# Loading the last sample block's value pages into a freed key slot of the attention page ring

A Trainium2 kernel in raw Bass, reviewed for correctness before it was run.

## The reference

~~~python
import math
import jax, jax.numpy as jnp
from jax import lax
import numpy as np
D_MODEL = 2048
BATCH = 1
SEQ = 256
DEPTH = 2
DEC_BATCH = 8
DEC_SEQ = 8
PAST_LEN = 2048
PAGE_SIZE = 128
N_A_LAYERS = DEPTH // 2
N_B_LAYERS = DEPTH - N_A_LAYERS
HEAD_SIZE_A = 64
N_HEADS_A = D_MODEL // HEAD_SIZE_A
D_DECAY_LORA = max(32, int(round(1.8 * math.sqrt(D_MODEL) / 32)) * 32)
D_AAA_LORA = max(32, int(round(1.8 * math.sqrt(D_MODEL) / 32)) * 32)
HEAD_DIM_B = 128
N_HEADS_B = D_MODEL // HEAD_DIM_B
Q_BLOCK = 128
RMS_EPS = 1e-6
LNX_EPS = 64e-5
kernel_name = "rwkv7_yoco_stickbreaking_step"
def _rmsnorm(x, g):
    xf = x.astype(jnp.float32)
    y = xf * lax.rsqrt(jnp.mean(xf * xf, axis=-1, keepdims=True) + RMS_EPS)
    return (y * g.astype(jnp.float32)).astype(x.dtype)
def _wkv7_scan(S0, r, w, k, v, kk, a):
    def step(S, inp):
        r_t, w_t, k_t, v_t, kk_t, a_t = inp
        sa = jnp.einsum("bhvk,bhk->bhv", S, -kk_t)
        S = (S * w_t[:, :, None, :] + sa[..., None] * (kk_t * a_t)[:, :, None, :]
             + v_t[..., None] * k_t[:, :, None, :])
        o_t = jnp.einsum("bhvk,bhk->bhv", S, r_t)
        return S, o_t
    seq = tuple(jnp.moveaxis(t, 1, 0) for t in (r, w, k, v, kk, a))
    S, o = lax.scan(step, S0, seq)
    return jnp.moveaxis(o, 0, 1), S
def _rwkv7_mix(h, shift_prev, S0, mu, w_rkvg, w0, w1, w2, a0, a1, a2,
               k_k, k_a, r_k, lnx_g, lnx_b, w_o):
    B, T, D = h.shape
    f32 = jnp.float32
    H, N = N_HEADS_A, HEAD_SIZE_A
    h_prev = jnp.concatenate([shift_prev[:, None, :].astype(h.dtype), h[:, :-1]], axis=1)
    xs = h[None] + (h_prev - h)[None] * mu[:, None, None, :].astype(h.dtype)
    r, k, v, g = jnp.einsum("pbtd,pde->pbte", xs[:4], w_rkvg)
    w_raw = -jax.nn.softplus(-(w0 + jnp.tanh(xs[4] @ w1) @ w2).astype(f32)) - 0.5
    decay = jnp.exp(-jnp.exp(w_raw))
    a = jax.nn.sigmoid((a0 + (xs[5] @ a1) @ a2).astype(f32))
    heads = lambda t: t.astype(f32).reshape(B, T, H, N)
    r, k, v, decay, a = heads(r), heads(k), heads(v), heads(decay), heads(a)
    kk = k * k_k.astype(f32).reshape(H, N)
    kk = kk / jnp.maximum(jnp.sqrt(jnp.sum(kk * kk, axis=-1, keepdims=True)), 1e-12)
    k = k * (1.0 + (a - 1.0) * k_a.astype(f32).reshape(H, N))
    o, S = _wkv7_scan(S0.astype(f32), r, decay, k, v, kk, a)
    mean = jnp.mean(o, axis=-1, keepdims=True)
    var = jnp.mean(jnp.square(o - mean), axis=-1, keepdims=True)
    o = ((o - mean) * lax.rsqrt(var + LNX_EPS) * lnx_g.astype(f32).reshape(H, N)
         + lnx_b.astype(f32).reshape(H, N))
    o = o + jnp.sum(r * k * r_k.astype(f32), axis=-1, keepdims=True) * v
    o = o.reshape(B, T, D).astype(h.dtype) * jax.nn.silu(g)
    return o @ w_o, h[:, -1], S.astype(S0.dtype)
def _shared_kv(h, kv_norm, w_kv):
    B, T, _ = h.shape
    k, v = jnp.split(_rmsnorm(h, kv_norm) @ w_kv, 2, axis=-1)
    return (k.reshape(B, T, N_HEADS_B, HEAD_DIM_B), v.reshape(B, T, N_HEADS_B, HEAD_DIM_B))
def _stick_breaking(q, k, v, q_pos, k_pos, logit_bias):
    f32 = jnp.float32
    B, Tq, H, d = q.shape
    qb_size = Q_BLOCK if Tq % Q_BLOCK == 0 else Tq
    nb = Tq // qb_size
    scale = 1.0 / math.sqrt(d)
    kf, vf = k.astype(f32), v.astype(f32)
    bias = logit_bias.astype(f32)[None, :, None, None]
    qb = jnp.moveaxis(q.reshape(B, nb, qb_size, H, d), 1, 0)
    pb = q_pos.reshape(nb, qb_size)
    def block(args):
        q_i, p_i = args
        z = jnp.einsum("bqhd,bkhd->bhqk", q_i.astype(f32), kf) * scale + bias
        mask = (k_pos[None, :] < p_i[:, None])[None, None]
        log_keep = jnp.where(mask, jax.nn.log_sigmoid(-z), 0.0)
        log_rest = lax.cumsum(log_keep, axis=3, reverse=True) - log_keep
        att = jnp.where(mask, jnp.exp(jax.nn.log_sigmoid(z) + log_rest), 0.0)
        return jnp.einsum("bhqk,bkhd->bqhd", att, vf)
    o = lax.map(block, (qb, pb))
    return jnp.moveaxis(o, 0, 1).reshape(B, Tq, H, d).astype(q.dtype)
def _sb_mix(h, k, v, q_pos, k_pos, w_qg, logit_bias, w_o):
    B, T, D = h.shape
    q, g = jnp.split(h @ w_qg, 2, axis=-1)
    o = _stick_breaking(q.reshape(B, T, N_HEADS_B, HEAD_DIM_B), k, v, q_pos, k_pos, logit_bias)
    return (o.reshape(B, T, D) * jax.nn.silu(g)) @ w_o
def setup_inputs(seed: int = 0) -> dict:
    key = jax.random.key(seed)
    ks = jax.random.split(key, 32)
    f32 = jnp.float32
    D = D_MODEL
    nrm = lambda i, shape: jax.random.normal(ks[i], shape, f32)
    n_pages = PAST_LEN // PAGE_SIZE
    n_used = DEC_BATCH * n_pages
    n_pool = n_used + max(1, n_used // 4)
    page_table = jax.random.permutation(ks[6], n_pool)[:n_used].reshape(DEC_BATCH, n_pages).astype(jnp.int32)
    return {
        "x_prompt": nrm(0, (BATCH, SEQ, D)),
        "x_sample": nrm(1, (DEC_BATCH, DEC_SEQ, D)),
        "state_shift": nrm(2, (N_A_LAYERS, DEC_BATCH, D)),
        "state_wkv": 0.1 * nrm(3, (N_A_LAYERS, DEC_BATCH, N_HEADS_A, HEAD_SIZE_A, HEAD_SIZE_A)),
        "cache_k": nrm(4, (n_pool, PAGE_SIZE, N_HEADS_B, HEAD_DIM_B)),
        "cache_v": nrm(5, (n_pool, PAGE_SIZE, N_HEADS_B, HEAD_DIM_B)),
        "page_table": page_table,
        "a_norm": 1.0 + 0.02 * nrm(7, (N_A_LAYERS, D)),
        "a_mu": jax.random.uniform(ks[8], (N_A_LAYERS, 6, D), f32),
        "a_w_rkvg": nrm(9, (N_A_LAYERS, 4, D, D)) * D ** -0.5,
        "a_w0": jax.random.uniform(ks[10], (N_A_LAYERS, D), f32, minval=-3.0, maxval=1.0),
        "a_w1": nrm(11, (N_A_LAYERS, D, D_DECAY_LORA)) * D ** -0.5,
        "a_w2": nrm(12, (N_A_LAYERS, D_DECAY_LORA, D)) * 0.1 * D_DECAY_LORA ** -0.5,
        "a_a0": 0.1 * nrm(13, (N_A_LAYERS, D)),
        "a_a1": nrm(14, (N_A_LAYERS, D, D_AAA_LORA)) * D ** -0.5,
        "a_a2": nrm(15, (N_A_LAYERS, D_AAA_LORA, D)) * 0.1 * D_AAA_LORA ** -0.5,
        "a_k_k": 0.85 + 0.05 * nrm(16, (N_A_LAYERS, D)),
        "a_k_a": 1.0 + 0.05 * nrm(17, (N_A_LAYERS, D)),
        "a_r_k": 0.1 * nrm(18, (N_A_LAYERS, N_HEADS_A, HEAD_SIZE_A)),
        "a_lnx_g": 1.0 + 0.02 * nrm(19, (N_A_LAYERS, D)),
        "a_lnx_b": 0.02 * nrm(20, (N_A_LAYERS, D)),
        "a_w_o": nrm(21, (N_A_LAYERS, D, D)) * D ** -0.5,
        "kv_norm": 1.0 + 0.02 * nrm(22, (D,)),
        "w_kv": nrm(23, (D, 2 * D)) * D ** -0.5,
        "b_norm": 1.0 + 0.02 * nrm(24, (N_B_LAYERS, D)),
        "b_w_qg": nrm(25, (N_B_LAYERS, D, 2 * D)) * D ** -0.5,
        "b_logit_bias": jax.random.uniform(ks[28], (N_B_LAYERS, N_HEADS_B), f32, minval=-10.0, maxval=-4.0),
        "b_w_o": nrm(26, (N_B_LAYERS, D, D)) * D ** -0.5,
        "final_norm": 1.0 + 0.02 * nrm(27, (D,)),
    }
def reference(x_prompt, x_sample, state_shift, state_wkv, cache_k, cache_v, page_table,
              a_norm, a_mu, a_w_rkvg, a_w0, a_w1, a_w2, a_a0, a_a1, a_a2, a_k_k, a_k_a,
              a_r_k, a_lnx_g, a_lnx_b, a_w_o, kv_norm, w_kv, b_norm, b_w_qg, b_logit_bias,
              b_w_o, final_norm):
    B, T, D = x_prompt.shape
    Bs, Ts, _ = x_sample.shape
    n_pages = page_table.shape[1]
    past_len = n_pages * cache_k.shape[1]
    pos_prompt = jnp.arange(T, dtype=jnp.int32)
    k_pos_sample = jnp.arange(past_len + Ts, dtype=jnp.int32)
    q_pos_sample = past_len + jnp.arange(Ts, dtype=jnp.int32)
    h_p, h_s = x_prompt, x_sample
    shift_p, wkv_p, shift_s, wkv_s = [], [], [], []
    k_p = v_p = k_s_new = v_s_new = k_s_all = v_s_all = None
    for i in range(DEPTH):
        if i < N_A_LAYERS:
            w_args = (a_mu[i], a_w_rkvg[i], a_w0[i], a_w1[i], a_w2[i], a_a0[i], a_a1[i], a_a2[i],
                      a_k_k[i], a_k_a[i], a_r_k[i], a_lnx_g[i], a_lnx_b[i], a_w_o[i])
            out_p, sh_p, S_p = _rwkv7_mix(_rmsnorm(h_p, a_norm[i]),
                                          jnp.zeros((B, D), x_prompt.dtype),
                                          jnp.zeros((B,) + state_wkv.shape[2:], state_wkv.dtype),
                                          *w_args)
            out_s, sh_s, S_s = _rwkv7_mix(_rmsnorm(h_s, a_norm[i]), state_shift[i], state_wkv[i],
                                          *w_args)
            h_p = h_p + out_p
            h_s = h_s + out_s
            shift_p.append(sh_p); wkv_p.append(S_p)
            shift_s.append(sh_s); wkv_s.append(S_s)
        else:
            if i == N_A_LAYERS:
                k_p, v_p = _shared_kv(h_p, kv_norm, w_kv)
                k_s_new, v_s_new = _shared_kv(h_s, kv_norm, w_kv)
                k_past = cache_k[page_table].reshape(Bs, past_len, N_HEADS_B, HEAD_DIM_B)
                v_past = cache_v[page_table].reshape(Bs, past_len, N_HEADS_B, HEAD_DIM_B)
                k_s_all = jnp.concatenate([k_past.astype(k_s_new.dtype), k_s_new], axis=1)
                v_s_all = jnp.concatenate([v_past.astype(v_s_new.dtype), v_s_new], axis=1)
            j = i - N_A_LAYERS
            h_p = h_p + _sb_mix(_rmsnorm(h_p, b_norm[j]), k_p, v_p, pos_prompt, pos_prompt,
                                b_w_qg[j], b_logit_bias[j], b_w_o[j])
            h_s = h_s + _sb_mix(_rmsnorm(h_s, b_norm[j]), k_s_all, v_s_all, q_pos_sample,
                                k_pos_sample, b_w_qg[j], b_logit_bias[j], b_w_o[j])
    y_prompt = _rmsnorm(h_p, final_norm)
    y_sample = _rmsnorm(h_s, final_norm)
    new_shift_prompt = jnp.stack(shift_p)
    new_wkv_prompt = jnp.stack(wkv_p)
    new_shift_sample = jnp.stack(shift_s)
    new_wkv_sample = jnp.stack(wkv_s)
    return (y_prompt, y_sample, new_shift_prompt, new_wkv_prompt, k_p, v_p,
            new_shift_sample, new_wkv_sample, k_s_new, v_s_new)
_drawn_inputs = setup_inputs
def setup_inputs(seed=0):
    import zlib
    import numpy as np
    out = dict(_drawn_inputs(seed))
    spreads = {}
    factors = {'a_w1': 5.793,
     'a_w2': 5.987,
     'a_k_k': 3.556,
     'a_lnx_g': 6.903,
     'a_lnx_b': 6.741,
     'kv_norm': 2.827,
     'b_norm': 8.0,
     'final_norm': 2.828}
    for name, (base, spread) in spreads.items():
        noise = np.random.default_rng([zlib.crc32(name.encode()), seed]).standard_normal(out[name].shape)
        drawn = base * np.exp(spread * noise) if base else spread * noise
        out[name] = __import__('jax').numpy.asarray(drawn.astype(out[name].dtype))
    for name, factor in factors.items():
        out[name] = (out[name] * factor).astype(out[name].dtype)
    return out
~~~

## The kernel before

This version passed the check below.

Parts that the change does not touch are left out, as marked.

~~~python
import math
from contextlib import ExitStack
import concourse.bass as bass
from concourse import mybir
F32 = mybir.dt.float32
F32R = mybir.dt.float32r
I32 = mybir.dt.int32
ALU = mybir.AluOpType
ACT = mybir.ActivationFunctionType
P = 128
D = 2048
NM = D // P
SEQ, NB, TS = 256, 8, 8
TOK = SEQ + NB * TS
LORA = 96
NHB, DH = 16, 128
PAGE, NPAGE = 128, 16
L = 64
NCH = SEQ // L
RMS_EPS, LNX_EPS = 1e-6, 64e-5
DECAY = math.exp(-0.5)
SCALE = 1.0 / math.sqrt(DH)
VECS = ["a_norm", "kv_norm", "b_norm", "final_norm", "mu0", "mu1", "mu2", "mu3", "mu4", "mu5",
        "w0", "a0", "k_k", "k_a", "r_k", "lnx_g", "lnx_b"]
VEC = {n: i for i, n in enumerate(VECS)}
PROJ = ["r", "k", "v", "g", "wo", "q", "kk", "kv", "g2", "bo"]
PB = {n: i for i, n in enumerate(PROJ)}
GATED = ("g", "g2")
RESIDUAL = ("wo", "bo")
SPILL = [n for n in PROJ if n not in RESIDUAL] + ["s", "a"]
SP_I = {n: i for i, n in enumerate(SPILL)}
QC = 4
GW = 512
LEAD = 4
class Core:
    pass
def weight_buffers(nc, ctx, c_):
    def sb(name, shape):
        return ctx.enter_context(nc.sbuf_tensor(c_.name(name), shape, F32))
# ... lines 40 to 42 left out
def x_buffers(nc, ctx, c_):
    c_.xhi = ctx.enter_context(nc.sbuf_tensor(c_.name("xhi"), [P, NM, TOK], F32R))
    c_.xlo = ctx.enter_context(nc.sbuf_tensor(c_.name("xlo"), [P, NM, TOK], F32R))
def weight_chunk(c_, n, grp, q):
    group = c_.W[n] if isinstance(grp, int) else c_.W[n][bass.ds(grp, 1)].rearrange("o q p k n -> (o q) p k n")
    return (group[grp] if isinstance(grp, int) else group)[q]
def load_group(c_, sp, n, grp, prior):
# ... lines 50 to 53 left out
def store_group(c_, sp, n, grp, g_all, spilled):
    sp.wait_ge(c_.evacuated, 4 * g_all + 4 + LEAD)
    dst = c_.spill[SP_I[PROJ[n]]].rearrange("m p t -> p m t")[:, bass.ds(4 * grp, 4), :]
    sp.dma_start(dst, c_.stage[:]).then_inc(c_.stored, 16)
def sp_projection(c_, sp, n, nxt, first_store, groups=4):
# ... lines 59 to 120 left out
def dve_evacuate(c_, dve, n, g_all, grp, tiles=range(4), banks=None):
# ... lines 122 to 124 left out
    for m in tiles:
        dve.wait_ge(c_.bank_full, 4 * g_all + m + 1)
        ps = (c_.psP if banks is None else banks)[:, m, 0:TOK]
        if name in RESIDUAL:
            r = c_.resT[:, bass.ds(4 * grp + m, 1), :].rearrange("p a t -> p (a t)")
            dve.tensor_tensor(r, ps, r, ALU.add).then_inc(c_.evacuated, 1)
            continue
# ... lines 132 to 222 left out
HS = 64
CH = NCH + 1
TILES = NM
ORDER = """
# ... lines 227 to 235 left out
AT = {x: k / len(ORDER) for k, x in enumerate(ORDER)}
# ... lines 237 to 247 left out
LAST_G = 4 * PB["wo"] - 1
FIRST_WO = 4 * PB["wo"]
# ... lines 250 to 273 left out
READ_BY = {"AB": ("v", "D", "FR", "KK"), "s4": ("v", "D4s", "s3"), "Vn": ("a", "Vn"), "Bn": ("a", "Bn"),
# ... lines 275 to 294 left out
class Stage:
    def __init__(self, nc, ctx, x):
        def marks(engine):
            return Marks(ctx.enter_context(nc.semaphore(f"rw_{x}{engine}")), steps_of(x, engine))
        self.t, self.v, self.a, self.g = (marks(e) for e in "tvag")
def mask_buffers(nc, ctx, c_):
    def sb(name, shape):
        return ctx.enter_context(nc.sbuf_tensor("rw_" + name, shape, F32))
    c_.masks = ctx.enter_context(nc.semaphore("rw_masks"))
# ... lines 304 to 358 left out
RSTART, ALONE, WOVEN = 23.0, 7.0, 11.8
PAIRED = 8
DOWNS, UPS = 2 * 4, 2 * NM
FIRST_DOWN, FIRST_UP = 8, 12
# ... lines 363 to 378 left out
def opening_and_mixing(nc, c_, a):
    with ExitStack() as ctx:
        def sb(name, shape, dt=F32):
            return ctx.enter_context(nc.sbuf_tensor(name, shape, dt))
        def sem(name):
            return ctx.enter_context(nc.semaphore(name))
        with ExitStack() as at_first:
            shT = at_first.enter_context(nc.sbuf_tensor("shT", [P, NM, NB], F32))
# ... lines 387 to 390 left out
        psX = ctx.enter_context(nc.psum_tensor("psX", [P, 4, 512], F32))
# ... lines 392 to 673 left out
def recurrence(nc, c_, a):
    with ExitStack() as ctx:
        def sem(name):
            return ctx.enter_context(nc.semaphore("rw_" + name))
        def sb(name, shape):
            return ctx.enter_context(nc.sbuf_tensor("rw_" + name, shape, F32))
        F, Q, R = (Stage(nc, ctx, x) for x in "FPR")
# ... lines 681 to 688 left out
        AR = [sb(f"AR{j}", [P, CH, 2, L]) for j in range(3)]
        PC, BONUS = ([sb(f"{x}{j}", [P, TOK]) for j in range(3)] for x in ("PC", "BONUS"))
        BZ, KZ = ([sb(f"{x}{j}", [P, CH, L]) for j in range(2)] for x in ("BZ", "KZ"))
        D, Dt, D2, D2t, D4t, W = (sb(x, [P, CH, L]) for x in ("D", "Dt", "D2", "D2t", "D4t", "W"))
        Yt, E, Et = (sb(x, [P, NCH, L]) for x in ("Yt", "E", "Et"))
        FR, KK = ([sb(f"{x}{j}", [P, NCH, 2, L]) for j in range(2)] for x in ("FR", "KK"))
# ... lines 695 to 697 left out
        ST, SA = ([sb(f"{x}{j}", [P, HS]) for j in range(NCH)] for x in ("ST", "SA"))
# ... lines 699 to 702 left out
        psF = ctx.enter_context(nc.psum_tensor("rw_psF", [P, 512], F32))
        psP = c_.psP
        psR = ctx.enter_context(nc.psum_tensor("rw_psR", [P, 3, 512], F32))
        banks_p, banks_r = Banks(psP, "P", 4), Banks(psR, "R", 3)
        s_in = {x: sem("in_" + x) for x in ins}
        v_in, s0_in = [sem(f"in_v{j}") for j in range(2)], [sem(f"s0_in{j}") for j in range(2)]
        wkv_stored, wkvp_stored, less_ready = sem("wkv_stored"), sem("wkvp_stored"), sem("less_ready")
        gate_exp, gate_ln = sem("gate_exp"), sem("gate_ln")
# ... lines 711 to 713 left out
        def loaded(eng, x, t):
            if x == "v":
                eng.wait_ge(v_in[t % 2], 16 * (t // 2 + 1))
            else:
                eng.wait_ge(s_in[x], 16 * (t + 1))
# ... lines 719 to 726 left out
        def _(sp):
            def spilled(x, t):
                return c_.spill[SP_I[x]][t]
            def load(x, t):
                if x == "v":
                    sp.dma_start(vin[t % 2][:], spilled(x, t)).then_inc(v_in[t % 2], 16)
                else:
                    sp.dma_start(ins[x][:], spilled(x, t)).then_inc(s_in[x], 16)
# ... lines 735 to 1380 left out
NT = 16 * (BO - WO + 1)
MASKED = -1e30
ZW = P + SEQ
KB = 2
NBLK = NPAGE // KB
BK = KB * PAGE
NEW = NB * TS
NK = NB * NBLK
KRING, VRING, HRING, GRING = 2, 3, 4, 6
SHARING = 2
AT_BIASQ, AT_LANES, AT_SETS = 0, 1, 5
AT_BIAS = AT_SETS + SHARING
AT_MASK = AT_BIAS + NHB
AT_NEW = AT_MASK + ZW
AT_COLS = AT_NEW + 2 * NEW - TS
AT_LATE = AT_COLS - AT_BIAS
# ... lines 1397 to 1400 left out
CHUNK, SHARED = 7.0, 11.8
FIRST_SHARED = 24
WINDOW = FIRST_SHARED * CHUNK
SAMPLE = WINDOW + 5.0
HEADS, HEAD = WINDOW + (first_chunk(BO) - FIRST_SHARED) * SHARED + 4.0, 8.7
NEWS, NEWLY = HEADS + 26.0, 13.5
BLOCK, BLOCK_WITH_HEADS = 13.4, 10.8
CATCHING_UP = 8.0
BLOCKS = (HEADS - SAMPLE) / BLOCK
ENDING = HEADS + BLOCK_WITH_HEADS * (NK + 1.8 - BLOCKS)
# ... lines 1411 to 1418 left out
def split_time(i):
    first = first_chunk(BO)
    if i == first:
        return max(block_time(NK - 1, 0.95), head_time(NHB - 1, 2.95))
    if i == first + 1:
        return block_time(NK - 1, 1.45)
    return chunk_time(i - 1) + 0.2
def low_time(i):
# ... lines 1427 to 1429 left out
def load_time(i):
    first = first_chunk(BO)
    if i == first:
        return max(block_time(NK - KRING - 1, 0.7), new_time(NB, 0.3), head_time(NHB - 1, 0.6))
    if first < i < first + 4:
        return block_time(NK - 2, 1.7) + 0.1 * (i - first)
    return low_time(i - 4) + 2.6 + 0.01 * (i % 4)
def unscaled_time(m):
# ... lines 1438 to 1440 left out
def evacuation_time(i, m):
    return chunk_time(i) + chunk_span(i) * (m + 1) / 4 + 0.3
def block_time(k, part=0.0):
    ahead = min(k + part, BLOCKS)
    return SAMPLE + BLOCK * ahead + BLOCK_WITH_HEADS * (k + part - ahead) - (CATCHING_UP if 1 <= k < BLOCKS - 1 else 0.0)
# ... lines 1446 to 1449 left out
def sample_ended(b):
    return block_time(NBLK * max(b, SHARING - 1) + NBLK - 1, 2.3)
def once_or_twice(u):
    return u + 1 + min(u + 1, SHARING)
def loads_of(k):
    return 32 * (k // 2 + 1 + min(k // 2 + 1, SHARING * NBLK // 2))
def combine_time(b):
    return max(sample_ended(b), new_time(b, 1.0)) + 1.0
def in_weights_place(nc):
    with ExitStack() as place:
        def sb(name, shape):
            return place.enter_context(nc.sbuf_tensor("at_" + name, shape, F32))
        kN, vS = sb("kN", [P, NHB, NEW]), sb("vS", [P, NHB, NEW])
        vnew = sb("vnew", [NEW, D])
        Q, K, V = ([sb(f"p_{x}{j}", [P, SEQ]) for j in range(HRING)] for x in "qkv")
# ... lines 1465 to 1470 left out
        G = [sb(f"p_g{j}", [P, SEQ]) for j in range(GRING)]
# ... lines 1472 to 1475 left out
def trunk(nc, c_, a):
    with ExitStack() as ctx:
        def sb(name, shape, dt=F32):
            return ctx.enter_context(nc.sbuf_tensor("at_" + name, shape, dt))
        def sem(name):
            return ctx.enter_context(nc.semaphore("at_" + name))
        kraw, vraw = sb("kraw", [P, KRING, KB, NHB, PAGE]), sb("vraw", [P, VRING, D])
        stage, xtmp, rs = sb("stage", [P, 4, TOK]), sb("xtmp", [P, 4, TOK]), sb("rs", [P, TOK])
        qS, gS, oN, oS = (sb(x, [P, NHB, NEW]) for x in ("qS", "gS", "oN", "oS"))
        qp = sb("qp", [P, 2, 4, 160])
        z, w = (sb(x, [P, 2, BK]) for x in ("z", "w"))
        st, osb = sb("st", [P, 2, KB, P]), sb("osb", [P, DH])
        pt = sb("pt", [1, NB * NPAGE], I32)
        biasQ = c_.consts[:, 3:4]
        bias_of = [c_.consts[:, 8 + u:9 + u] for u in range(SHARING)] + [biasQ] * (NB - SHARING)
        kN, vS, vnew, Q, K, V, late, z_n, w_n, qn, st_n, er, osn, zp, G, zadd, wp, rp, attT, vn, yp = c_.in_weights_place
        wraw, whi, wlo, psP = c_.wraw, c_.whi, c_.wlo, c_.psP
        bias, mask, new_mask = (late[:, x - AT_BIAS:y - AT_BIAS] for x, y in
                                ((AT_BIAS, AT_MASK), (AT_MASK, AT_NEW), (AT_NEW, AT_COLS)))
        psO, psS, psT, psM = (ctx.enter_context(nc.psum_tensor("at_ps" + x, [P, 512], F32)) for x in "OSTM")
        ps_fin = psM[:, 0:P]
        psA, psB, psE, psF = (psP[:, j] for j in range(4))
        pn_z, pn_turn, pn_fin, pn_er = psE[:, 0:NEW], psE[0:NEW, 64:192], psE[:, 192:320], psE[:, 320:448]
        k_in, v_in = [sem(f"k_in{j}") for j in range(2)], [sem(f"v_in{j}") for j in range(2)]
        pt_in, fixed_in, late_in, made = sem("pt_in"), sem("fixed_in"), sem("late_in"), sem("made")
        kn_ready, vs_in, gs_ready = sem("kn_ready"), sem("vs_in"), sem("gs_ready")
        pool_sq, pool_acc, act_sq, acc_ready, summed = (sem(x) for x in ("pool_sq", "pool_acc", "act_sq", "acc", "summed"))
        un_hi = sem("un_hi")
        qs_ready, sig_exp, sig_ln, sig_ready = (sem(x) for x in ("qs_ready", "sig_exp", "sig_ln", "sig_ready"))
        q_ready, scored, valued, z_ready = (sem(x) for x in ("q_ready", "scored", "valued", "z_ready"))
        abs_ready, exp_ready, ln_ready, sp_ready = (sem(x) for x in ("abs", "exp", "ln", "sp"))
        rc_ready, arg_ready, att_ready = (sem(x) for x in ("rc", "arg", "att"))
        att_turned, st_ready, laned = sem("att_turned"), sem("st"), sem("laned")
        o_copied, final_summed, final_out = sem("o_copied"), sem("final_summed"), sem("final_out")
        c_scaled, c_added, c_hi, c_low = (sem(x) for x in ("c_scaled", "c_added", "c_hi", "c_low"))
        n_q, n_vturned, n_vnew = sem("n_q"), sem("n_vturned"), sem("n_vnew")
        Nt, Na, Nv = (Marks(sem("new_" + x), names.split()) for x, names in
                       (("t", "scored turned valued spread picked"), ("a", "abs exp ln att er st"),
                        ("v", "z sp rc arg l0 l1 l2 l3 o gate")))
        p_q_in, p_k_in, p_v_in = ([sem(f"p_{x}_in{j}") for j in range(HRING)] for x in "qkv")
        p_g_in = [sem(f"p_g_in{j}") for j in range(GRING)]
        p_scored, p_vturned, p_turned, p_valued = (sem(x) for x in ("p_scored", "p_vturned", "p_turned", "p_valued"))
        p_zadd, p_z, p_sp, p_rc, p_arg, p_y = (sem(x) for x in ("p_zadd", "p_z", "p_sp", "p_rc", "p_arg", "p_y"))
        p_abs, p_exp, p_ln, p_vn, p_att, p_attT = (sem(x) for x in ("p_abs", "p_exp", "p_ln", "p_vn", "p_att", "p_attT"))
        p_hi, p_low = sem("p_hi"), sem("p_low")
        y_scaled, y_normed, y_stored = (sem(x) for x in ("y_scaled", "y_normed", "y_stored"))
        acc, sq = xtmp[:, 0], [xtmp[:, 1 + j] for j in range(3)]
        all_split = 4 * (GW0 + 20)
        heads_from = 4 * (GW0 + 20)
        banks_free = 4 * (GW0 + 20) + LEAD
        def spilled_before(n):
            return 16 * (16 + 4 * (n - QP)) + 1
        def times(h):
            return 16 * (h // HRING + 1)
        def lane(i):
            return c_.consts[:, 4 + i:5 + i]
        def by_head(x):
            return x.rearrange("p (h q) -> p h q", q=TS)
        def of_sequence(x, b):
            return x[:, :, TS * b:TS * b + TS]
        def padded(x):
            return x.rearrange("p j (i x) -> p j i x", x=40)[:, :, :, 0:TS]
        def by_group(b):
            return qS[:, :, TS * b:TS * b + TS].rearrange("p (j i) q -> p j i q", j=4)
        def ones(n):
            return c_.ones[:, 0:1].to_broadcast([P, n])
        def quarter(x, q):
            return x[:, 4 * q:4 * q + 4]
        block = ctx.enter_context(nc.Block())
        @block.sync
        def _(sp):
            def sample_part(x):
                return c_.spill[SP_I[x]].rearrange("m p t -> p m t")[:, :, SEQ:TOK]
            def page(b, k, pg):
                return sp.value_load(pt[0:1, bass.ds(NPAGE * b + KB * (NBLK - 1 - k % NBLK) + pg, 1)])
            def load_chunk(i):
                n, grp, q, g_all = parts(i)
                sp.wait_ge(c_.wlo_ready, 4 * GW0 + i - 3)
                if i == first_chunk(BO):
                    Nv.wait(sp, "gate", NB - 1)
                elif i == first_chunk(BO) + 2:
                    sp.wait_ge(p_z, NHB)
                    sp.wait_ge(p_vturned, NHB)
                sp.dma_start(wraw[:, q], weight_chunk(c_, n, grp, q)).then_inc(c_.w_in[q], 16)
            def load_key(k, pg):
                if k >= KRING:
                    sp.wait_ge(scored, k - KRING + 1)
                u = k // NBLK
                if u >= SHARING:
                    src = a["cache_k"][bass.ds(page(u, k, pg), 1), :, :, :].rearrange("o d h s -> (o d) h s")
                    sp.dma_start(kraw[:, k % KRING, pg], src).then_inc(k_in[k % 2], 16)
                    return
                for b in range(SHARING):
                    src = a["cache_k"][bass.ds(page(b, k, pg), 1), :, 8 * u:8 * u + 8, :].rearrange("o d h s -> (o d) h s")
                    sp.dma_start(kraw[:, k % KRING, b, 8 * pg:8 * pg + 8], src).then_inc(k_in[k % 2], 16)
            def load_value(k, pg):
                i = KB * k + pg
                if i >= VRING:
                    sp.wait_ge(valued, i - VRING + 1)
                u = k // NBLK
                if u >= SHARING:
                    src = a["cache_v"][bass.ds(page(u, k, pg), 1), :, :, :].rearrange("o s h d -> (o s) (h d)")
                    sp.dma_start(vraw[:, i % VRING], src).then_inc(v_in[k % 2], 16)
                    return
                for b in range(SHARING):
                    src = a["cache_v"][bass.ds(page(b, k, pg), 1), :, 8 * u:8 * u + 8, :].rearrange("o s h d -> (o s) (h d)")
                    sp.dma_start(vraw[:, i % VRING, D // 2 * b:D // 2 * b + D // 2], src).then_inc(v_in[k % 2], 16)
            def weights():
                for i in range(7, NT):
                    yield load_time(i)
                    load_chunk(i)
            def pages():
                for i in range(KRING * KB):
                    yield load_time(20) + 1.0 + 0.1 * i
                    load_key(i // KB, i % KB)
                for i in range(VRING):
                    yield load_time(21) + 0.1 * i
                    load_value(i // KB, i % KB)
                keys = [(block_time(k - KRING, 0.4) + 0.1 * pg, load_key, k, pg)
                        for k in range(KRING, NK) for pg in range(KB)]
                values = [(block_time((i - VRING) // KB, 1.6 + 0.2 * ((i - VRING) % KB)), load_value, i // KB, i % KB)
                          for i in range(VRING, KB * NK)]
                for t, load, k, pg in sorted(keys + values, key=lambda x: x[0]):
                    yield t
                    load(k, pg)
            def stores():
                for i in range(first_chunk(QP) + 3, first_chunk(BO), 4):
                    n, grp, q, g_all = parts(i)
                    yield evacuation_time(i, 3) + 3.0
                    sp.wait_ge(c_.evacuated, 4 * g_all + 4 + LEAD)
                    dst = c_.spill[SP_I[PROJ[n]]].rearrange("m p t -> p m t")[:, 4 * grp:4 * grp + 4, :]
                    sp.dma_start(dst, stage[:]).then_inc(c_.stored, 16)
            def news():
                yield low_time(first_chunk(BO) - 1) + 2.6
                sp.wait_ge(c_.wlo_ready, all_split)
                sp.wait_ge(c_.stored, spilled_before(G2))
                sp.dma_start(late[:], a["at_fixed"][:, AT_BIAS:AT_COLS]).then_inc(late_in, 16)
                sp.dma_start(vS[:], sample_part("kv")).then_inc(vs_in, 16)
            def heads():
                for h in range(NHB):
                    j = h % HRING
                    yield max(head_time(h, -2.6), low_time(first_chunk(BO) - 1) + 2.7)
                    if h >= HRING:
                        sp.wait_ge(p_scored, h - HRING + 1)
                        sp.wait_ge(p_vturned, h - HRING + 1)
                    sp.dma_start(Q[j][:], c_.spill[SP_I["q"]][h][:, 0:SEQ]).then_inc(p_q_in[j], 16)
                    sp.dma_start(K[j][:], c_.spill[SP_I["kk"]][h][:, 0:SEQ]).then_inc(p_k_in[j], 16)
                    sp.dma_start(V[j][:], c_.spill[SP_I["kv"]][h][:, 0:SEQ]).then_inc(p_v_in[j], 16)
            def gates():
                for h in range(NHB):
                    yield max(head_time(h, -1.2), HEADS + 22.0 if h >= 4 * 3 else HEADS - 1.0)
                    if h == 0:
                        sp.wait_ge(c_.bank_full, heads_from)
                    if h >= GRING:
                        sp.wait_ge(p_y, h - GRING + 1)
                    elif h % 4 == 0:
                        sp.wait_ge(c_.stored, spilled_before(G2) + 16 * (h // 4 + 1))
                    sp.dma_start(G[h % GRING][:], c_.spill[SP_I["g2"]][h][:, 0:SEQ]).then_inc(p_g_in[h % GRING], 16)
            sp.dma_start(pt[:], a["page_table"].rearrange("(o b) n -> o (b n)", o=1)).then_inc(pt_in, 16)
            sp.dma_start(c_.consts[:, 3:8 + SHARING], a["at_fixed"][:, AT_BIASQ:AT_BIAS]).then_inc(fixed_in, 16)
            sp.wait_ge(pt_in, 16)
            side_by_side(weights(), pages(), stores(), news(), heads(), gates())
            for m0, m1 in ((0, 4), (4, 8), (8, 12), (12, NM)):
                sp.wait_ge(y_normed, m1 // 4 + 3)
                sp.dma_start(a["o_y"][:, m0:m1], c_.resT[:, m0:m1]).then_inc(y_stored, 16)
            sp.wait_ge(y_stored, 64)
            sp.wait_ge(c_.stored, spilled_before(BO))
        @block.gpsimd
        def _(pool):
            pool.memset(qp[:], 0.0).then_inc(made, 1)
            def squares(n, j):
                for m in range(12):
                    yield evacuation_time(first_chunk(n) + 4 * (m // 4) + 3, m % 4) + 2.0
                    pool.wait_ge(c_.evacuated, 4 * 4 * n + m + 1 + LEAD)
                    r = c_.resT[:, m]
                    if m == 0:
                        pool.tensor_tensor(acc, r, r, ALU.mult).then_inc(pool_acc, 1)
                    else:
                        pool.wait_ge(pool_acc, 12 * j + m)
                        pool.tensor_tensor(sq[0], r, r, ALU.mult).then_inc(pool_sq, 1)
                        pool.wait_ge(pool_sq, 11 * j + m)
                        pool.tensor_tensor(acc, acc, sq[0], ALU.add).then_inc(pool_acc, 1)
            def queries():
                pool.wait_ge(made, 1)
                for u in range(NB):
                    yield SAMPLE - 3.0 if u == 0 else block_time(NBLK * (u - 1), 6.0 if u == 1 else 1.0)
                    if u < SHARING:
                        pool.wait_ge(qs_ready, 8 * u + 8)
# ... lines 1664 to 1666 left out
                        continue
                    pool.wait_ge(scored, NBLK * (u - 1))
                    pool.tensor_copy(padded(qp[:, u % 2]), by_group(u)).then_inc(q_ready, 1)
            def news():
# ... lines 1671 to 1674 left out
                for b in range(NB):
                    yield new_time(b, -0.6)
                    if b >= 2:
                        Nt.wait(pool, "scored", b - 2)
                    pool.tensor_copy(padded(qn[:, b % 2]), by_group(b)).then_inc(n_q, 1)
            def heads():
# ... lines 1681 to 1690 left out
        def _(act):
# ... lines 1692 to 1746 left out
            def sample():
                for k in range(NK):
                    yield block_time(k, 0.42)
                    z_, w_ = z[:, k % 2], w[:, k % 2]
                    act.wait_ge(z_ready, k + 1)
# ... lines 1752 to 1758 left out
                    act.activation(w_, w_, ACT.Ln, bias=c_.ones[:, 0:1]).then_inc(ln_ready, 1)
                    yield block_time(k, 0.8)
                    act.wait_ge(arg_ready, k + 1)
                    act.activation(z_, z_, ACT.Exp).then_inc(att_ready, 1)
            def turned():
                for k in range(NK):
                    yield block_time(k, 1.38)
                    act.wait_ge(att_turned, k + 1)
                    if k >= 2:
                        act.wait_ge(valued, KB * (k - 1))
                    act.activation(st[:, k % 2].rearrange("p t r -> p (t r)"), psT[:, 0:BK], ACT.Copy).then_inc(st_ready, 1)
            def combined():
# ... lines 1771 to 1851 left out
        def _(dve):
# ... lines 1853 to 1921 left out
            def sample():
                for k in range(NK):
                    z_, w_ = z[:, k % 2], w[:, k % 2]
                    yield block_time(k, 0.36)
                    dve.wait_ge(scored, k + 1)
                    if k == 0:
                        dve.wait_ge(fixed_in, 16)
                    if k >= 2:
                        dve.wait_ge(att_turned, k - 1)
                    dve.tensor_scalar(z_, psS[:, 0:BK], bias_of[k // NBLK], None, ALU.add).then_inc(z_ready, 1)
                    yield block_time(k, 0.55)
                    dve.wait_ge(ln_ready, k + 1)
                    dve.scalar_tensor_tensor(out=w_, in0=z_, scalar=0.0, in1=w_, op0=ALU.max,
                                             op1=ALU.add).then_inc(sp_ready, 1)
                    dve.wait_ge(sp_ready, k + 1)
                    dve.tensor_tensor_scan(out=w_[:, BK - 1::-1], data0=ones(BK), data1=w_[:, BK - 1::-1],
                                           initial=0.0 if k % NBLK == 0 else w[:, (k - 1) % 2, 0:1],
                                           op0=ALU.mult, op1=ALU.add).then_inc(rc_ready, 1)
                    dve.wait_ge(rc_ready, k + 1)
                    dve.tensor_tensor(z_, z_, w_, ALU.subtract).then_inc(arg_ready, 1)
            def finals():
                for b in range(NB):
                    yield block_time(NBLK * b + NBLK - 1, 1.9)
                    dve.wait_ge(valued, KB * NBLK * (b + 1))
                    if b:
                        dve.wait_ge(final_summed, b)
                    dve.tensor_scalar(osb[:], psO[:, 0:DH], lane(0), None, ALU.mult).then_inc(laned, 1)
                    for i in range(1, 4):
                        dve.wait_ge(laned, 3 * b + i)
                        dve.scalar_tensor_tensor(out=osb[:], in0=psO[:, DH * i:DH * i + DH], scalar=lane(i), in1=osb[:],
                                                 op0=ALU.mult, op1=ALU.add).then_inc(laned if i < 3 else o_copied, 1)
                    yield block_time(NBLK * b + NBLK - 1, 2.25)
                    dve.wait_ge(final_summed, b + 1)
                    if b >= SHARING:
# ... lines 1956 to 1973 left out
            def news():
                for b in range(NB):
                    yield new_time(b, 0.1)
                    Nt.wait(dve, "scored", b)
                    if b == 0:
                        dve.wait_ge(late_in, 16)
# ... lines 1980 to 2056 left out
        def _(pe):
# ... lines 2058 to 2092 left out
                    last = pe.matmul(out, wl, hi, start=False, stop=False)
                return last
            def products_of_last(pe, m):
                return products_of(pe, first_chunk(BO), m, TOK - TS, TOK)
            def early():
                i = first_chunk(BO)
                g_all = parts(i)[3]
                for m in range(4):
                    yield block_time(NK - 1, (1.46, 1.47, 2.1, 2.3)[m])
                    if m == 0:
                        pe.wait_ge(c_.wlo_ready, 4 * GW0 + i + 1)
                        pe.wait_ge(p_low, NHB)
                        pe.wait_ge(c_low, NB - 1)
                    elif m == 2:
                        Nv.wait(pe, "gate", NB - 1)
                    pe.wait_ge(c_.evacuated, 4 * g_all + m - 3 + LEAD)
                    products_of(pe, i, m, 0, TOK - TS)
            def norm(n, j):
                yield evacuation_time(first_chunk(n) + 15, 3) + (2.0 if j else 7.0)
                pe.wait_ge(acc_ready, 4 * (j + 1))
                if j:
                    pe.wait_ge(final_out, once_or_twice(NB - 1))
                pe.matmul(psM[:, 0:TOK], c_.ones[:], acc, start=True, stop=True).then_inc(summed, 1)
            def sample():
                for k in range(NK):
                    b = k // NBLK
                    yield block_time(k)
                    pe.wait_ge(k_in[k % 2], loads_of(k))
                    if k % NBLK == 0:
                        pe.wait_ge(q_ready, once_or_twice(b))
                    if k:
                        pe.wait_ge(z_ready, k)
                    for i in range(4):
                        for j in range(4):
                            keys = kraw[:, k % KRING, :, 4 * j + i, :]
                            if b < SHARING:
                                keys = kraw[:, k % KRING, j // 2].rearrange("p (t h) s -> p t h s", t=KB)[:, :, 4 * (j % 2) + i, :]
                            last = pe.matmul(psS[32 * j:32 * j + 32, 0:BK].rearrange("p (t s) -> p t s", t=KB),
                                             qp[:, b % 2, j, 32 * i:32 * i + 32], keys, start=(i == 0), stop=(i == 3))
                    last.then_inc(scored, 1)
            def turns():
                for k in range(NK):
                    b = k // NBLK
                    yield block_time(k, 1.3)
                    pe.wait_ge(att_ready, k + 1)
                    if k:
                        pe.wait_ge(st_ready, k)
                    for pg in range(KB):
                        last = pe.transpose(psT[:, pg * P:(pg + 1) * P], z[:, k % 2, pg * P:(pg + 1) * P], c_.ident[:])
                    last.then_inc(att_turned, 1)
                    yield block_time(k, 1.5)
                    pe.wait_ge(v_in[k % 2], loads_of(k))
                    pe.wait_ge(st_ready, k + 1)
                    if k % NBLK == 0 and b:
                        pe.wait_ge(o_copied, b)
                    for pg in range(KB):
                        for g in range(4):
                            last = pe.matmul(psO[32 * g:32 * g + 32, :], st[:, k % 2, pg, 32 * g:32 * g + 32],
                                             vraw[:, (KB * k + pg) % VRING, 512 * g:512 * g + 512],
                                             start=(k % NBLK == 0 and pg == 0),
                                             stop=(k % NBLK == NBLK - 1 and pg == KB - 1))
                        last.then_inc(valued, 1)
                    if k % NBLK == NBLK - 1:
                        yield block_time(k, 2.2)
                        pe.wait_ge(o_copied, b + 1)
                        if b == 0:
                            pe.wait_ge(c_.rs_ready, 2)
                        else:
                            pe.wait_ge(final_out, once_or_twice(b - 1))
                        pe.transpose(ps_fin, osb[:], c_.ident[:]).then_inc(final_summed, 1)
            def news():
                yield NEWS - 5.0
                pe.wait_ge(vs_in, 16)
                pe.wait_ge(c_.evacuated, banks_free)
                for h in range(NHB):
                    if h == 8:
                        pe.wait_ge(n_vnew, 2)
                    last = pe.transpose(psP[0:NEW, 2 + h // 4 % 2, P * (h % 4):P * (h % 4) + P], vS[:, h], c_.ident[:])
                    if h % 8 == 7:
                        last.then_inc(n_vturned, 1)
                for b in range(NB):
                    yield new_time(b)
                    pe.wait_ge(n_q, b + 1)
                    if b == 0:
                        pe.wait_ge(kn_ready, 1)
                        pe.wait_ge(n_vnew, 4)
                    else:
                        Nv.wait(pe, "gate", b - 1)
                    for i in range(4):
                        for j in range(4):
                            last = pe.matmul(pn_z[32 * j:32 * j + 32, :], qn[:, b % 2, j, 32 * i:32 * i + 32],
                                             kN[:, 4 * j + i, :], start=(i == 0), stop=(i == 3))
                    Nt.done(last, "scored")
                    yield new_time(b, 0.5)
                    Na.wait(pe, "att", b)
                    Nt.done(pe.transpose(pn_turn, z_n[:], c_.ident[:]), "turned")
                    yield new_time(b, 0.6)
                    Na.wait(pe, "st", b)
                    if b:
                        Nv.wait(pe, "l3", b - 1)
                    for g in range(4):
                        last = pe.matmul(psF[32 * g:32 * g + 32, :], st_n[:, 32 * g:32 * g + 32],
                                         vnew[:, 512 * g:512 * g + 512], start=True, stop=True)
                    Nt.done(last, "valued")
                    Na.wait(pe, "er", b)
                    Nt.done(pe.matmul(pn_er, er[:], c_.ident[:], start=True, stop=True), "spread")
                    yield new_time(b, 0.78)
                    Nv.wait(pe, "l3", b)
                    Nt.done(pe.transpose(pn_fin, osn[:], c_.ident[:]), "picked")
            def heads():
                for h in range(NHB):
                    j = h % HRING
                    yield head_time(h)
                    pe.wait_ge(p_q_in[j], times(h))
                    pe.wait_ge(p_k_in[j], times(h))
                    if h == 0:
                        pe.wait_ge(c_.evacuated, banks_free)
# ... lines 2210 to 2240 left out
def program(nc, a):
    c_ = Core()
    with ExitStack() as ctx:
        def sb(name, shape, dt=F32):
            return ctx.enter_context(nc.sbuf_tensor(name, shape, dt))
        def sem(name):
            return ctx.enter_context(nc.semaphore(name))
# ... lines 2248 to 2255 left out
        c_.spill = [a["o_" + x] if x in ("kk", "kv") else
                    nc.dram_tensor("spill_" + x, [NM, P, TOK], F32, kind="Internal").ap() for x in SPILL]
# ... lines 2258 to 2267 left out
        c_.psP = ctx.enter_context(nc.psum_tensor("psP", [P, 4, 512], F32))
# ... lines 2269 to 2281 left out
        with ExitStack() as cm:
            mask_buffers(nc, cm, c_)
            c_.stage = cm.enter_context(nc.sbuf_tensor("stage_a", [P, 4, TOK], F32))
            with ExitStack() as ch:
                weight_buffers(nc, ch, c_)
                c_.hT = ch.enter_context(nc.sbuf_tensor("hT", [P, NM, TOK], F32))
                c_.delta = ch.enter_context(nc.sbuf_tensor("delta", [P, NM, TOK], F32))
# ... lines 2289 to 2291 left out
OUTS = (("o_y", (P, NM, TOK)), ("o_shift", (P, NM, NB + 1)),
# ... lines 2293 to 2307 left out
def laid_out(inputs):
# ... lines 2309 to 2325 left out
    sets = np.stack([np.repeat(np.tile(bias[8 * u:8 * u + 8], 2), TS) for u in range(SHARING)], axis=1)
# ... lines 2327 to 2331 left out
    out["weights"] = np.stack([square[x].reshape(4, QC, P, 4, GW).transpose(3, 0, 2, 1, 4) for x in PROJ])
    for x in ("cache_v", "page_table"):
        out[x] = inputs[x]
    return out
def kernel(**inputs):
# ... lines 2337 to 2341 left out
    for name, value in laid_out(inputs).items():
        arrays["in_" + name] = np.ascontiguousarray(value)
        a[name] = nc.dram_tensor("in_" + name, arrays["in_" + name].shape,
                                 mybir.dt.from_np(arrays["in_" + name].dtype), kind="ExternalInput").ap()
    for name, shape in OUTS:
        a[name] = nc.dram_tensor(name, shape, F32, kind="ExternalOutput").ap()
# ... lines 2348 to 2360 left out
~~~

## The change

The last of the 64 sample blocks used to wait for slots of the three-deep value ring before its two value pages could load, which put those loads on the critical path at the end. No keys are fetched after block 63, so the key slot of block 62 is free once that block has been scored. The change loads the last block's two value pages there as soon as `scored` reaches NK-1. The value matmuls pick the right source through `values_of`.

~~~diff
--- before.py
+++ after.py
@@ -1538,8 +1538,13 @@
         def by_group(b):
             return qS[:, :, TS * b:TS * b + TS].rearrange("p (j i) q -> p j i q", j=4)
         def ones(n):
             return c_.ones[:, 0:1].to_broadcast([P, n])
+        def last_values(pg):
+            return kraw[:, (NK - 2) % KRING, pg].rearrange("p h s -> p (h s)")
+        def values_of(k, pg, g):
+            page = last_values(pg) if k == NK - 1 else vraw[:, (KB * k + pg) % VRING]
+            return page[:, 512 * g:512 * g + 512]
         def quarter(x, q):
             return x[:, 4 * q:4 * q + 4]
         block = ctx.enter_context(nc.Block())
         @block.sync
@@ -1569,11 +1574,16 @@
                     src = a["cache_k"][bass.ds(page(b, k, pg), 1), :, 8 * u:8 * u + 8, :].rearrange("o d h s -> (o d) h s")
                     sp.dma_start(kraw[:, k % KRING, b, 8 * pg:8 * pg + 8], src).then_inc(k_in[k % 2], 16)
             def load_value(k, pg):
                 i = KB * k + pg
+                u = k // NBLK
+                if k == NK - 1:
+                    sp.wait_ge(scored, NK - 1)
+                    src = a["cache_v"][bass.ds(page(u, k, pg), 1), :, :, :].rearrange("o s h d -> (o s) (h d)")
+                    sp.dma_start(last_values(pg), src).then_inc(v_in[k % 2], 16)
+                    return
                 if i >= VRING:
                     sp.wait_ge(valued, i - VRING + 1)
-                u = k // NBLK
                 if u >= SHARING:
                     src = a["cache_v"][bass.ds(page(u, k, pg), 1), :, :, :].rearrange("o s h d -> (o s) (h d)")
                     sp.dma_start(vraw[:, i % VRING], src).then_inc(v_in[k % 2], 16)
                     return
@@ -1593,9 +1603,10 @@
                     load_value(i // KB, i % KB)
                 keys = [(block_time(k - KRING, 0.4) + 0.1 * pg, load_key, k, pg)
                         for k in range(KRING, NK) for pg in range(KB)]
                 values = [(block_time((i - VRING) // KB, 1.6 + 0.2 * ((i - VRING) % KB)), load_value, i // KB, i % KB)
-                          for i in range(VRING, KB * NK)]
+                          for i in range(VRING, KB * (NK - 1))]
+                values += [(block_time(NK - 2, 0.45 + 0.1 * pg), load_value, NK - 1, pg) for pg in range(KB)]
                 for t, load, k, pg in sorted(keys + values, key=lambda x: x[0]):
                     yield t
                     load(k, pg)
             def stores():
@@ -2147,9 +2158,9 @@
                         pe.wait_ge(o_copied, b)
                     for pg in range(KB):
                         for g in range(4):
                             last = pe.matmul(psO[32 * g:32 * g + 32, :], st[:, k % 2, pg, 32 * g:32 * g + 32],
-                                             vraw[:, (KB * k + pg) % VRING, 512 * g:512 * g + 512],
+                                             values_of(k, pg, g),
                                              start=(k % NBLK == 0 and pg == 0),
                                              stop=(k % NBLK == NBLK - 1 and pg == KB - 1))
                         last.then_inc(valued, 1)
                     if k % NBLK == NBLK - 1:
~~~

## The check

The check is the build for the chip, then a run in the instruction-level simulator with its race detector on. The run must end, and the outputs must be finite and agree with the reference within bounds. The ways it can end:

A. it passes
B. a data race: two accesses to the same memory (SBUF, PSUM or DRAM) that nothing orders, a PSUM bank conflict among them
C. a semaphore race: a wait that different increments can meet, or an increment or clear that is not ordered with a wait and can change what the wait sees
D. deadlock or hang: instructions wait on each other for ever, whether the build finds the cycle, the simulator stops, or the run times out
E. NaN or inf turns up in an output or on the way
F. wrong values: finite, but they differ from the reference by more than the check allows
G. a read of memory that was never written or still holds another tile's data, or an access out of bounds
H. the build refuses the kernel: no space, an operand or instruction that the hardware rules do not allow, or a check of the builder such as low-precision accumulation
I. the chip stops the program with an error

## The review, before the run

Constants: NK=64, KB=2, NBLK=8, KRING=2, VRING=3, SHARING=2. The last block is k=63, its pages are i=126 and i=127, and its sequence is u=7, so the unshared path is the right one.

**Target buffer.** `last_values(pg)` is `kraw[:, 0, pg]`, because (64-2)%2=0. Slot 0 is last written by the keys of k=62 and last read by the scoring of k=62. That scoring ends with `last.then_inc(scored, 1)`, raising `scored` to 63. The load waits `sp.wait_ge(scored, NK - 1)`, which is 63, so the reuse is ordered. Keys of k=63 sit in slot 1, and no k=64 exists. Safe.

**Shape and layout.** `kraw[:, 0, pg]` is [P, 16, 128], contiguous, and flattens to [P, 2048]. That matches the `(h d)` row of the cache page. The 512-column slices match the former operand. Safe.

**Value ring.** Pages i=124 and i=125 still wait for `valued` 122 and 123, so slots 1 and 2 are free when written. Page counts and `valued` totals (128) are unchanged. Safe.

**SP order and deadlock.** The yields place i=123 at block position 61.6, i=124 at 61.8, the two new loads at 62.45 and 62.55, and i=125 at 62.6. The new wait needs only the scoring of k=62. That scoring depends on keys issued near 60.4 and on `z_ready` 62, so nothing in the cycle depends on i=125. No hang.

**Semaphore total.** `loads_of(63)` = 32*(32+8) = 1280. Odd blocks give 8*64 + 24*32 = 1280 on `v_in[1]`. The final wait needs every increment, so block 63's own reads are ordered.

**`v_in[1]` shared by blocks 61 and 63.** This is the least trustworthy place. Parity semaphores are sound only if a block's loads are issued after the wait of the block two earlier has passed, or once that block's loads are otherwise known to have landed.

In the old code i=126 waited for `valued` >= 124, meaning block 61's value products were complete. PE had therefore already passed `pe.wait_ge(v_in[k % 2], loads_of(k))` for k=61. The general case is the same: i=2k waits for `valued` >= 2k-2, which is all of block k-2.

The new branch returns before that wait and relies on `scored` >= 63 alone. On PE, `sample()` scores k=62 at block position 62. `turns()` transposes block 61 at 62.3 and reaches the value wait of block 61 at 62.5. The increment of `scored` to 63 therefore comes before PE's block 61 wait in program order.

SP's last preceding waits on `valued` are >= 121 for i=123 and >= 122 for i=124. Those cover only block 60. The wait for `valued` >= 123, which would prove that block 61's wait had passed, belongs to i=125 and now comes after the new loads.

With numbers: `v_in[1]` stands at 1216 after block 59. PE waits for `loads_of(61)` = 32*(31+8) = 1248. The possible increments are 16 from i=122, 16 from i=123, 16 from i=126 and 16 from i=127. Any two full loads reach 1248. For example, i=122 and early increments of i=123 and i=126 can satisfy it while i=123 is still writing `vraw[:, 0]`.

Issuing both loads from SP does not close this. The Trainium skill's page "DMA: Bandwidth & Descriptors" says completions are not FIFO per issuing engine, and that two in-flight DMAs sharing a semaphore can satisfy a wait before the earlier one has landed.

The schedule probably lets i=123 land first: it is issued soon after 61.5 and used near 62.5, about 10 µs later. The values would then be right in a single run. Nothing in the code orders it, however, and the race detector is on. The `scored` chain contains no edge from PE's block 61 wait to SP's new DMA.

A consequent data race on `vraw[:, 0]` is possible in principle. The direct defect is the ambiguous wait on `v_in[1]`.

**Numerics, NaN, build.** The arithmetic is the same, the memory is written before use, and no new allocation is made.

Chances: A 9%, B 8%, C 78%, D 2%, E 0.5%, F 1%, G 0.5%, H 0.5%, I 0.5%.

Forecast: C

## The result

The version failed with a semaphore race.

~~~text
SemaphoreRace: PE (I-26839) waits for semaphore $171 at_v_in1 >= 1248, which can be met by SP (I-16521) (incremented it to 1232), SP (I-16545) (incremented it to 1248) and also by SP (I-16564) (incremented it to 1264), SP (I-16572) (incremented it to 1280): on hardware the wait may pass after either.
~~~

## The repair

A later version passed the same check. Against the failing version:

~~~diff
--- before.py
+++ after.py
@@ -1494,19 +1494,19 @@
                                 ((AT_BIAS, AT_MASK), (AT_MASK, AT_NEW), (AT_NEW, AT_COLS)))
         psO, psS, psT, psM = (ctx.enter_context(nc.psum_tensor("at_ps" + x, [P, 512], F32)) for x in "OSTM")
         ps_fin = psM[:, 0:P]
         psA, psB, psE, psF = (psP[:, j] for j in range(4))
         pn_z, pn_turn, pn_fin, pn_er = psE[:, 0:NEW], psE[0:NEW, 64:192], psE[:, 192:320], psE[:, 320:448]
         k_in, v_in = [sem(f"k_in{j}") for j in range(2)], [sem(f"v_in{j}") for j in range(2)]
         pt_in, fixed_in, late_in, made = sem("pt_in"), sem("fixed_in"), sem("late_in"), sem("made")
         kn_ready, vs_in, gs_ready = sem("kn_ready"), sem("vs_in"), sem("gs_ready")
         pool_sq, pool_acc, act_sq, acc_ready, summed = (sem(x) for x in ("pool_sq", "pool_acc", "act_sq", "acc", "summed"))
-        un_hi = sem("un_hi")
+        un_hi, v_last = sem("un_hi"), sem("v_last")
         qs_ready, sig_exp, sig_ln, sig_ready = (sem(x) for x in ("qs_ready", "sig_exp", "sig_ln", "sig_ready"))
         q_ready, scored, valued, z_ready = (sem(x) for x in ("q_ready", "scored", "valued", "z_ready"))
         abs_ready, exp_ready, ln_ready, sp_ready = (sem(x) for x in ("abs", "exp", "ln", "sp"))
         rc_ready, arg_ready, att_ready = (sem(x) for x in ("rc", "arg", "att"))
         att_turned, st_ready, laned = sem("att_turned"), sem("st"), sem("laned")
         o_copied, final_summed, final_out = sem("o_copied"), sem("final_summed"), sem("final_out")
         c_scaled, c_added, c_hi, c_low = (sem(x) for x in ("c_scaled", "c_added", "c_hi", "c_low"))
         n_q, n_vturned, n_vnew = sem("n_q"), sem("n_vturned"), sem("n_vnew")
         Nt, Na, Nv = (Marks(sem("new_" + x), names.split()) for x, names in
@@ -1573,19 +1573,19 @@
                 for b in range(SHARING):
                     src = a["cache_k"][bass.ds(page(b, k, pg), 1), :, 8 * u:8 * u + 8, :].rearrange("o d h s -> (o d) h s")
                     sp.dma_start(kraw[:, k % KRING, b, 8 * pg:8 * pg + 8], src).then_inc(k_in[k % 2], 16)
             def load_value(k, pg):
                 i = KB * k + pg
                 u = k // NBLK
                 if k == NK - 1:
                     sp.wait_ge(scored, NK - 1)
                     src = a["cache_v"][bass.ds(page(u, k, pg), 1), :, :, :].rearrange("o s h d -> (o s) (h d)")
-                    sp.dma_start(last_values(pg), src).then_inc(v_in[k % 2], 16)
+                    sp.dma_start(last_values(pg), src).then_inc(v_last, 16)
                     return
                 if i >= VRING:
                     sp.wait_ge(valued, i - VRING + 1)
                 if u >= SHARING:
                     src = a["cache_v"][bass.ds(page(u, k, pg), 1), :, :, :].rearrange("o s h d -> (o s) (h d)")
                     sp.dma_start(vraw[:, i % VRING], src).then_inc(v_in[k % 2], 16)
                     return
                 for b in range(SHARING):
                     src = a["cache_v"][bass.ds(page(b, k, pg), 1), :, 8 * u:8 * u + 8, :].rearrange("o s h d -> (o s) (h d)")
@@ -2146,19 +2146,19 @@
                     b = k // NBLK
                     yield block_time(k, 1.3)
                     pe.wait_ge(att_ready, k + 1)
                     if k:
                         pe.wait_ge(st_ready, k)
                     for pg in range(KB):
                         last = pe.transpose(psT[:, pg * P:(pg + 1) * P], z[:, k % 2, pg * P:(pg + 1) * P], c_.ident[:])
                     last.then_inc(att_turned, 1)
                     yield block_time(k, 1.5)
-                    pe.wait_ge(v_in[k % 2], loads_of(k))
+                    pe.wait_ge(*((v_in[k % 2], loads_of(k)) if k < NK - 1 else (v_last, 16 * KB)))
                     pe.wait_ge(st_ready, k + 1)
                     if k % NBLK == 0 and b:
                         pe.wait_ge(o_copied, b)
                     for pg in range(KB):
                         for g in range(4):
                             last = pe.matmul(psO[32 * g:32 * g + 32, :], st[:, k % 2, pg, 32 * g:32 * g + 32],
                                              values_of(k, pg, g),
                                              start=(k % NBLK == 0 and pg == 0),
                                              stop=(k % NBLK == NBLK - 1 and pg == KB - 1))
~~~

## Which parts matter

Each of these was run through the same check:

- only the part of the repair at lines 1503 to 1503 (from `un_hi = sem("un_hi")`) of the failing version: failed with a semaphore race, as before
- the repair without its part at lines 1582 to 1582 (from `sp.dma_start(last_values(pg), src).then_inc(v_in[k % 2], 16)`) of the failing version: failed with a semaphore race, as before
- the repair without its part at lines 2155 to 2155 (from `pe.wait_ge(v_in[k % 2], loads_of(k))`) of the failing version: deadlocked ("DeadlockException: Deadlock detected! / simulate(): machine quiescent with 7 timeline(s) still parked — deadlock: /   core 0 I-16592: parked on SemWait { wait: SyncWait { sync_type: semaphore, id: 100, ant_name: Some("wlo_ready"), wait_mode: sem_ge_imm, wait_value: Some(146), wait_reg: None }, receive_overhead_ns: 0 }")

## Why

The fault is the new branch of `load_value` for k = 63. It signals `sp.dma_start(last_values(pg), src).then_inc(v_in[k % 2], 16)`, and the only order it asks for is `sp.wait_ge(scored, NK - 1)`. It returns before `sp.wait_ge(valued, i - VRING + 1)`, the wait that every other late page takes.

Blocks 61 and 63 both use `v_in[1]`. PE waits for block 61 with `pe.wait_ge(v_in[k % 2], loads_of(k))`. There `loads_of(61)` is 32 * (31 + 8) = 1248, and `loads_of(59)` is 1216. From 1216 the semaphore receives 16 each from pages 122, 123, 126 and 127, in SP order, giving 1232, 1248, 1264 and 1280. These are the four values in the tool's message. The wait means "pages 122 and 123 have landed", but any two of the four increments raise the count to 1248.

This is harmless only if pages 126 and 127 cannot be issued until pages 122 and 123 are known to have landed, for instance because PE has passed the wait of block 61. Before the change page 126 waited for `valued` >= 124, which is the end of block 61's value products, so PE was past that wait.

In the failing version `scored` reaches 63 when PE finishes scoring block 62, yielded at position 62. PE reaches the value wait of block 61 later, at 62.5. SP's earlier waits do not help: page 123 asks for `valued` >= 121 and page 124 for 122, which prove only block 60. Page 125 asks for 123, which would prove block 61's wait passed, but it stands at 62.6, after the new loads at 62.45 and 62.55.

The repair gives the last two loads their own semaphore. `v_in[1]` then ends at 1248, so the wait for block 61 needs every increment made on it. The wait for block 63 becomes `v_last` >= `16 * KB` = 32, which needs both new loads. This is a cure and does not merely silence the check, because no foreign increment can meet either wait any more.

The runs of parts show that the pieces belong together:
- Declaring `v_last` alone changes nothing, and the race remains.
- With the declaration and the new wait, but the loads still signalling `v_in[1]`, the run fails with a semaphore race as before.
- With the loads on `v_last` but the old wait kept, the run deadlocks. In code order the loads come first, in SP's `load_value`. The waiter comes later, in PE's `turns()`, and asks for `v_in[1]` >= 1280 at k = 63. That semaphore has no increment left after 1248, so nothing can ever meet that wait.

The one parked instruction printed waits on `wlo_ready`. How the stall reaches it runs partly through lines left out.

The borrowed key slot, `last_values`, `values_of` and the rearranged list of load times stay as they were in the repaired version, so they are not the fault in themselves. Making the branch wait for `valued` >= 2 * (NK - 2) = 124 should also restore the order, but it would delay the loads the change set out to advance (not run).

The evidence does not show that any value came out wrong in the failing run. The tool reports which increments can meet the wait, not a bad read.

## On a chip

The fault could do harm on a chip: PE could pass the wait of block 61 while page 123 is still landing in `vraw[:, 0]`, and multiply stale values. The Trainium skill's page "DMA: Bandwidth & Descriptors" states that completions are not FIFO per issuing engine, and that two DMAs in flight on one semaphore have let a wait pass early on trn2. How likely it is here is not shown; the new loads are issued after pages 122 and 123.

## The review in hindsight

The review named both the cause and the letter. The deciding step was to ask what makes a semaphore shared by parity safe, and to find that the old wait had done a second job: "PE had therefore already passed `pe.wait_ge(v_in[k % 2], loads_of(k))` for k=61". It then checked that `scored` >= 63 comes before that PE wait, that SP's earlier waits on `valued` cover only block 60, and that page 125 now comes too late. Its figures of 1216, 1248 and 1280 agree with the tool's message.

One supporting remark is weaker than it sounds. "used near 62.5, about 10 µs later" reads the yield positions as elapsed time. They decide the order in which the code is emitted, no unit is printed for them, and nothing shown measures the gap. The forecast did not depend on this.

## What to carry to other kernels

When a load is moved earlier or its slot wait is replaced, list everything the old wait ordered. It may have guarded not only the buffer but also the consumer's earlier wait on the same semaphore.
Where two blocks in flight share a semaphore, a count that leaves out the later block's increments means "the earlier block landed" only if the later block's loads cannot be issued until that wait has passed or the earlier loads are otherwise known to have landed.
If the order is given up on purpose, give the early loads their own semaphore, check that a wait still orders the reuse of the buffer they write, and move the increments and the wait together: one without the other here left the race or deadlocked.
